# A change to a kernel

A Trainium2 kernel in raw Bass. Each change is traced through the code before it is run; then its result is given, and at the end why.

## The inputs

From the reference program:

~~~python
D_MODEL = 1024
BATCH = 1
SEQ = 256
DEPTH = 2
HEAD_DIM = 64
ATTN_WIDTH = D_MODEL // 2
N_Q_HEADS = ATTN_WIDTH // HEAD_DIM
N_KV_HEADS = 2
GQA_GROUP = N_Q_HEADS // N_KV_HEADS
KV_WIDTH = N_KV_HEADS * HEAD_DIM
WINDOW = 128
BLOCK = 128
N_BUCKETS = 32
MAX_DISTANCE = 128
SSM_GROUP_CH = 16
SSM_WIDTH = D_MODEL // 2
SSM_GROUPS = SSM_WIDTH // SSM_GROUP_CH
SSM_STATE = 64
DT_MIN = 1e-3
DT_MAX = 1e-1
N_BRANCHES = 2
IN_COLS = ATTN_WIDTH + 2 * KV_WIDTH + SSM_WIDTH + N_BRANCHES * D_MODEL
D_FF = 2816
N_EXPERTS = 8
TOP_K = 2
D_FF_EXPERT = 3584
N_DENSE = (DEPTH + 1) // 2
N_MOE = DEPTH // 2
PLE_DIM = 256
DEEPNORM_ALPHA = (2 * DEPTH) ** 0.25
DEEPNORM_BETA = (8 * DEPTH) ** -0.25
LN_EPS = 1e-5
NEG_INF = -1e30
kernel_name = "hybrid_swa_s5_moe_deepnorm"
~~~

The reference program's inputs, by name, type and shape:

~~~text
x: float32 [1, 256, 1024]
p: float32 [2, 1, 256, 256]
rel_bias: float32 [32, 8]
w_in: float32 [2, 1024, 3328]
attn_sinks: float32 [2, 8]
ssm_lambda_re: float32 [2, 32, 64]
ssm_lambda_im: float32 [2, 32, 64]
ssm_log_dt: float32 [2, 32]
ssm_b_re: float32 [2, 32, 64, 16]
ssm_b_im: float32 [2, 32, 64, 16]
ssm_c_re: float32 [2, 32, 16, 64]
ssm_c_im: float32 [2, 32, 16, 64]
ssm_d: float32 [2, 512]
w_glu: float32 [2, 512, 512]
b_glu: float32 [2, 512]
w_branch_attn: float32 [2, 512, 1024]
w_branch_ssm: float32 [2, 512, 1024]
w_out: float32 [2, 1024, 1024]
ln1_g: float32 [2, 1024]
ln1_b: float32 [2, 1024]
ffn_w_gate_up: float32 [1, 1024, 5632]
ffn_w_down: float32 [1, 2816, 1024]
moe_router: float32 [1, 1024, 8]
moe_w_gate_up: float32 [1, 8, 1024, 7168]
moe_w_down: float32 [1, 8, 3584, 1024]
ple_w_proj: float32 [2, 256, 1024]
ple_w_gate: float32 [2, 1024, 1024]
ln2_g: float32 [2, 1024]
ln2_b: float32 [2, 1024]
~~~

## The kernel

This version passes the check below. Parts that the changes do not touch are left out, as marked.

~~~python
from contextlib import ExitStack
import numpy as np
import concourse.bass as bass
from concourse import mybir
F32 = mybir.dt.float32
F32R = mybir.dt.float32r
I32 = mybir.dt.int32
U32 = mybir.dt.uint32
ALU = mybir.AluOpType
ACT = mybir.ActivationFunctionType
AX = mybir.AxisListType.X
P = 128
D = 1024
SEQ = 256
DEPTH = 2
KD = D // P
NB = SEQ // P
HEADS, HD, BUCKETS = 8, 64, 32
AW = 512
KA = AW // P
SG, SCH, SST = 32, 16, 64
CL = 4
NC = SEQ // CL
ST = SG * SST // P
DFF, DFE, NE, PLE = 2816, 3584, 8, 256
ALPHA = (2 * DEPTH) ** 0.25
EPS = 1e-5
NEG = -1e30
UNIT = 2048
RING = 6
SPLIT = 3
# ... lines 32 to 38 stand in the diff
FREED_BY = {22: 18, 23: 19, 24: 20, 25: 20, 26: 21, 27: 21}
DENSE_UNITS = 27
FFN_UNITS = 3 * FSTEPS
EXPERT_UNITS = 6 * ESTEPS
MOE_BASE = 2 * DENSE_UNITS + FFN_UNITS
SHORT_LAPS = ((0, 3), (23, 26))
LAYER_UNITS = DENSE_UNITS + FFN_UNITS
GEMM_GROUPS = 24
UNIT_OF_GROUP = {0: 0, 1: 1, 2: 2, 3: 3, 4: 4, 6: 5, 7: 6, 8: 7, 9: 8, 10: 9, 11: 10, 12: 11, 14: 12, 15: 13, 19: 15, 23: 17}
PLACE_IN_FULL = {5: 1, 13: 2, 16: 3, 17: 4, 18: 5, 20: 6, 21: 7, 22: 8}
LATE_HI = {12: "ring4", 13: "ring5", 14: "late", 15: "ring4", 16: "ring5", 17: "norm", 18: "ring4", 19: "late", 20: "ring5", 21: "ring4"}
EARLY_HI = {i: ("ring4", "ring5", "early")[i % 3] for i in range(11)} | {11: "turns"}
ROUNDS = ((0, range(8)), (1, range(4)), (1, range(4, 8)))
HI_PLACE = ({i: p for i, p in (EARLY_HI | LATE_HI).items() if i >= FIRST_SPLIT}, EARLY_HI | LATE_HI)
EARLY = 4
WARM = 6
GELU_C = 0.7978845608028654
BIAS_W = 3 * P
def constants():
    import math
    c = np.zeros((P, 4 * P + 8), np.float32)
    c[:, 0:P] = np.eye(P)
    c[:, P:2 * P] = np.arange(P)[None, :]
    c[:, 2 * P:3 * P] = np.arange(P)[:, None] < np.arange(P)[None, :]
    c[:, 3 * P:4 * P] = 1.0
    c[:, 4 * P:] = np.arange(8)[None, :]
    hot = np.zeros((BUCKETS + 1, BIAS_W), np.float32)
    for m in range(BIAS_W):
        dist = 2 * P - 1 - m
        if not 0 <= dist < P:
            hot[BUCKETS, m] = NEG
            continue
        half = BUCKETS // 2
        large = half + int(np.float32(np.log(np.float32(max(dist, 1)) / np.float32(half)))
                           / np.float32(math.log(128 / half)) * np.float32(BUCKETS - half))
        hot[dist if dist < half else min(large, BUCKETS - 1), m] = 1.0
    return c, hot
def program(nc, x, xT_in, pT_in, relb, hot_in, const_in, angles, bc_in,
            prep, w_in, w_glu, w_ba, w_bs, w_out, ln_in, w_gu, w_dn, router, moe_gu, moe_dn,
            w_pp, w_pg, bias_scratch, out):
    ctx = ExitStack()
    with ctx:
        BASE, END = 16512, 229344
        top = [0]
        def place(name, shape, dt=F32, at=None):
            n = int(np.prod(shape[1:]))
            if at is None:
                at = top[0]
                top[0] += -(-n // 8) * 8
                assert BASE + 4 * top[0] <= END, (name, top[0])
            return nc.alloc_sbuf_tensor_at(name, shape, dt, offset=BASE + 4 * at)
        def sem(name):
            return ctx.enter_context(nc.semaphore(name))
        ring = place("ring", [P, RING, UNIT])
        ringr = place("ring_split", [P, RING, UNIT], F32R, at=0)
        xa_at = top[0]
        xa = place("xa", [P, NB, D])
        xb_at = top[0]
        xb = place("xb", [P, NB, D])
        xbl = place("xbl", [P, NB, D], F32R, at=xb_at)
        lnp_at = top[0]
        lnp = place("lnp", [P, 2, D])
        cst = place("cst", [P, 4 * P + 8])
        small = place("small", [P, 48, 32])
        pT_at = top[0]
        pT = place("pT", [P, 2, SEQ])
        posm, comb = (place(n, [P, NB, 2 * NE + 8], at=pT_at + SEQ + i * 64) for i, n in enumerate(("posm", "comb")))
        xT_at = top[0]
        xT = place("xT", [P, KD, SEQ])
        rth, rtl = place("rth", [P, KD, 8], F32R), place("rtl", [P, KD, 8], F32R)
        npass = place("npass", [1, 8], I32)
        bias_at = top[0]
        bias = place("bias", [P, HEADS, SEQ])
        arena_at = top[0]
        ARENA = (END - BASE) // 4 - arena_at
        arena = place("arena", [P, ARENA // 8 * 8])
        GIN_AT, PROD_AT, CPOW_AT, SHIFTED_AT, TURNS_AT, RAW_AT = 7936, 12544, 16640, 20736, 24832, 26880
        LATE_AT = SHIFTED_AT
        xTh = place("xTh", [P, KD, SEQ], F32R, at=xT_at)
        xbh = place("xbh", [P, NB, D], F32R, at=lnp_at)
# ... lines 119 to 247 left out
        hi_ready, lo_ready = sem("unit_hi_ready"), sem("unit_lo_ready")
# ... lines 249 to 253 left out
        x0_hi, x0_lo = sem("input_hi_ready"), sem("input_lo_ready")
# ... lines 255 to 338 left out
        def is_split(l, i):
            return l == 1 or i >= FIRST_SPLIT
        def split_index(u):
            return u - PLAIN_UNITS
        def split_used(eng, u, laps=0):
            eng.wait_ge(unit_used, u + 1 + laps)
        def slot_free(eng, u):
# ... lines 346 to 352 left out
            elif i >= MIXER_UNITS:
                if l:
                    eng.wait_ge(lo_ready, split_index(u - RING) + 1)
# ... lines 356 to 391 left out
        def make_lo(eng, u, laps=0):
            eng.wait_ge(hi_ready, split_index(u) + 1 + laps * RING)
            hi, lo = parts(u)
            eng.tensor_tensor(lo, ring[:, ring_slot(u), :], hi.bitcast(F32), ALU.subtract).then_inc(lo_ready, 1)
# ... lines 396 to 512 left out
        def _(sp):
# ... lines 514 to 520 left out
            def load(u, src, slot):
                if not isinstance(u, int):
                    if in_moe[0]:
                        sp.wait_ge(lo_ready, u - RING + 1 - PLAIN_UNITS)
# ... lines 525 to 613 left out
        def _(pe):
# ... lines 615 to 683 left out
            for l in range(DEPTH):
# ... lines 685 to 689 left out
                def project(kind):
                    u, g = state["u"], state["g"]
                    split = is_split(*of_layer(u))
                    if split:
                        if l == 0:
                            pe.wait_ge(x0_lo, 1)
                        pe.wait_ge(lo_ready, split_index(u) + 1)
# ... lines 697 to 821 left out
                pe.wait_ge(lo_ready, split_index(u) + 1)
# ... lines 823 to 835 left out
                def branch(b, c, n):
                    v = u + 2 * (c // 4) + n
                    hi, lo = ((aTh, aTl), (gsh, gsl))[n]
                    if c % 4 == 0:
                        pe.wait_ge(lo_ready, split_index(v) + 1)
# ... lines 841 to 863 left out
                def by_token_halves(u, n, banks, hi, lo, before={}, first_block=None):
                    for i in range(n):
                        pe.wait_ge(lo_ready, split_index(u + i) + 1)
# ... lines 867 to 876 left out
                for i in range(4):
                    pe.wait_ge(lo_ready, split_index(u + i) + 1)
# ... lines 879 to 936 left out
                if l == 0:
                    def up(s, lap, par, free):
                        if free is not None:
                            pe.wait_ge(h_ready, free)
                        for o in range(2):
                            pe.wait_ge(lo_ready, split_index(s + o) + 1 + lap)
# ... lines 943 to 947 left out
                    def down(s, lap, par, ready, first=False, last=False):
                        pe.wait_ge(h_ready, ready)
                        pe.wait_ge(lo_ready, split_index(s) + 1 + lap)
# ... lines 951 to 987 left out
            def project(c, o, u, it, mid=None):
                n, w = units_of("g", c), 1 if c == CHUNKS - 1 else 2
                rows_ = KD // n
                for i in range(n):
                    if i == n // 2 and mid is not None:
                        mid()
                    pe.wait_ge(lo_ready, split_index(u + i) + 1 + it * EXPERT_UNITS)
# ... lines 995 to 1014 left out
            def down(i, u, it, mid=None):
# ... lines 1016 to 1018 left out
                for kk in range(2):
                    if kk and mid is not None:
                        mid()
                    pe.wait_ge(lo_ready, split_index(u) + 1 + it * EXPERT_UNITS)
# ... lines 1023 to 1337 left out
            def hidden_hi(i, y, e, p):
                act.activation(hidh[:, i % 2, :], slot_group(y, e, p)[:, :], ACT.Copy).then_inc(hT_ready, 1)
            def middle(it, e, p):
                lap = it * EXPERT_UNITS
                some_hi("g", 1, 2, 4, it), hidden_hi(0, 3, e, p), some_hi("d", 0, 0, 2, it)
                hidden_tanh(1, it, order[("g", 1)], lap)
                some_hi("u", 1, 0, 2, it)
                turned = slot_group(4, e, p)[:, 0:2 * P].rearrange("p (a b) -> p a b", a=2)
                act.activation(slotw[:], turned, ACT.Identity, accum_out=slot_gate).then_inc(spread_ready, 1)
                act.activation(spread[:], turned, ACT.Sign).then_inc(spread_ready, 1)
                act.wait_ge(spread_ready, 2 * it + 2)
                act.nop().then_inc(x_free[1], 1)
                some_hi("u", 1, 2, 4, it), hidden_hi(1, 5, e, p), some_hi("d", 1, 0, 2, it)
                some_hi("g", 2, 0, 4, it), hidden_hi(2, 6, e, p), some_hi("d", 2, 0, 2, it)
                hidden_tanh(2, it, order[("g", 2)], lap)
                some_hi("u", 2, 0, 4, it), hidden_hi(3, 7, e, p), some_hi("d", 3, 0, 2, it)
                some_hi("g", 3, 0, 2, it), some_hi("d", 4, 0, 1, it), hidden_hi(4, 8, e, p), some_hi("d", 4, 1, 2, it)
                hidden_tanh(3, it, order[("g", 3)], lap)
                some_hi("u", 3, 0, 2, it), some_hi("d", 5, 0, 1, it), hidden_hi(5, 9, e, p), some_hi("d", 5, 1, 2, it)
                make_hi(act, AHEAD_BASE, it * (EXPERT_UNITS // RING))
            def ending(e, p, second, last=False):
                lap = e * EXPERT_UNITS
                if last:
                    hidden_hi(ESTEPS - 1, 0, e, p)
                    some_hi("d", ESTEPS - 1, 1, 2, e, order_last)
                    ends = order_last
                else:
                    rows_hi(e, p, second)
                    some_hi("g", 0, 1, 4, e, order_ahead), hidden_hi(ESTEPS - 1, 0, e, p)
                    some_hi("d", ESTEPS - 1, 0, 2, e, order_ahead)
                    hidden_tanh(0, e + 1, order_ahead[("g", 0)], lap)
                    some_hi("u", 0, 0, 2, e, order_ahead)
                    ends = order_ahead
                for o in range(2):
                    if o == 0:
                        act.wait_ge(left_full, e + 1)
                    else:
                        split_used(act, ends[("d", ESTEPS - 1)] + 1, lap)
                    act.activation(yeh[:, o * 512:(o + 1) * 512], bank[2 + o][:, :], ACT.Copy, scale=slot_gate).then_inc(ye_hi, 1)
                if not last:
                    some_hi("u", 0, 2, 4, e, order_ahead), some_hi("g", 1, 0, 2, e + 1)
            some_hi("u", 0, 0, 2, 0, order_first)
            hidden_tanh(0, 0, order_first[("g", 0)], 0)
            some_hi("u", 0, 2, 4, 0, order_first), some_hi("g", 1, 0, 2, 0)
            middle(0, -1, 0)
            ending(0, 0, 1)
            middle(1, 0, 0)
            act.wait_ge(pass_ready, 1)
            pairs = act.value_load(npass[0:1, 0:1], min_val=NE // 2 - 1, max_val=NE - 1)
            with act.Fori(0, pairs) as pair:
                stage(pair + 1)
                with act.Fori(0, 2) as h:
                    e = 2 * pair + h + 1
                    ending(e, pair + 1, h)
                    middle(e + 1, e, pair + 1)
            ending(2 * pairs + 1, pairs, 0, True)
        @block.gpsimd
        def _(pool):
            c = Chain(pool, pool_step)
            pool.memset(zero, 0.0).then_inc(zero_ready, 1)
            c.link(pool.memset(half_neg, -0.5))
            def load_ln(n):
                if n:
                    pool.wait_ge(ln_used, 2 * n)
                pool.dma_start(lnp[:], ln_in[n]).then_inc(ln_dma, 16)
            def fill(*views):
                for v in views:
                    ins = pool.memset(v, 0.0)
                ins.then_inc(zeroed, 1)
            def zero_maps(l):
                fill(bpow.rearrange("p r a k c -> p (r a k c)"))
                fill(cpow.rearrange("p r a t c -> p (r a t c)"), c0[l].rearrange("p r a c -> p (r a c)"))
            def root(n):
                for b in range(NB):
                    pool.wait_ge(var_ready, NB * n + b + 1)
                    pool.tensor_tensor(norm_rstd[b], norm_veps[b], half_neg, ALU.pow).then_inc(rstd_ready, 1)
            fill(c0[0].rearrange("p r a c -> p (r a c)"))
            fill(cpow.rearrange("p r a t c -> p (r a t c)"))
            pool.wait_ge(zeroed, 2)
            pool.dma_start(pT[:], pT_in[0].rearrange("(k p) n -> p k n", p=P)).then_inc(pt_dma, 16)
# ... lines 1418 to 1423 stand in the diff
                    pool.wait_ge(zeroed, 3)
                    shift_inputs(pool.tensor_copy, g, (2, 3), shifted_ready[1])
                split_used(pool, l * LAYER_UNITS + 17)
                load_ln(2 * l)
                pool.wait_ge(pT_lo, l + 1)
                if l == 0:
                    root(0)
                    load_ln(1)
                    split_used(pool, MIXER_UNITS)
                    fill(shifted.rearrange("p a n -> p (a n)"))
                    pool.dma_start(pT[:], pT_in[1].rearrange("(k p) n -> p k n", p=P)).then_inc(pt_dma, 16)
                    pool.wait_ge(res_ready, 1)
                    zero_maps(1)
                    pool.wait_ge(zeroed, 5)
                    pool.wait_ge(raw_dma, 32)
                    temps = [xb[:, 0, 256 * i:256 * i + 256] for i in range(4)]
                    wide = (xb[:, 0, 0:512], xb[:, 0, 512:1024])
                    input_powers(pool, c.link, 1, wide, 8)
                    output_maps(pool, c.link, 1, temps)
                    output_powers(pool, c.link, 1, wide, 8, (0, 8))
                    pool.wait_ge(turns_used, 1)
                    make_turns(pool, c.link, temps[0:2], 1)
                    pool.nop().then_inc(turns_ready, 1)
                    root(1)
                else:
                    pool.dma_start(rt, router.rearrange("(k p) n -> p k n", p=P)).then_inc(rt_dma, 16)
                    root(2)
            pool.wait_ge(pass_ready, 1)
            pool.wait_ge(rows_done, 1)
            load_ln(3)
            for b in range(NB):
                pool.wait_ge(var_ready, 3 * NB + b + 1)
                pool.tensor_tensor(norm_rstd[b], norm_veps[b], half_neg, ALU.pow).then_inc(rstd_ready, 1)
        @block.vector
        def _(dve):
            c = Chain(dve, dve_step)
            link = c.link
            dve.wait_ge(angle_dma, 16)
            link(exp_accurate(dve, link, sm(DT), sm(LDT), sm(NR), sm(NI), sm(DEN)))
            dve.tensor_tensor(sm(RR), sm(LRE), sm(DT), ALU.mult).then_inc(decay_arg, 1)
            link(dve.tensor_tensor(sm(TH), sm(LIM), sm(DT), ALU.mult))
            link(dve.tensor_scalar(sm(K1), sm(TH), 0.15915494309189535, 12582912.0, ALU.mult, ALU.add))
            link(dve.tensor_scalar(sm(K1), sm(K1), -12582912.0, None, ALU.add))
            for part in (6.28125, 1.9340515136718750e-3, 1.2556659146e-06):
                link(dve.scalar_tensor_tensor(out=sm(TH), in0=sm(K1), scalar=-part, in1=sm(TH), op0=ALU.mult, op1=ALU.add))
            dve.tensor_scalar(sm(TH), sm(TH), -3.1415925, 3.1415925, ALU.max, ALU.min).then_inc(exp_in, 1)
            dve.wait_ge(exp_out, 2)
            link(dve.tensor_tensor(sm(CS), sm(SH), sm(SH), ALU.mult))
            link(dve.tensor_scalar(sm(CS), sm(CS), -2.0, 1.0, ALU.mult, ALU.add))
            dve.tensor_copy(sm(PWR), sm(CS))
            link(dve.tensor_copy(sm(PWI), sm(SN)))
            for j in range(7):
                a, b = sm(PWR + j), sm(PWI + j)
                dve.tensor_tensor(sm(K1), a, a, ALU.mult)
                dve.tensor_tensor(sm(K2), b, b, ALU.mult)
                link(dve.tensor_tensor(sm(PWI + j + 1), a, b, ALU.mult))
                dve.tensor_tensor(sm(PWR + j + 1), sm(K1), sm(K2), ALU.subtract)
                link(dve.tensor_scalar(sm(PWI + j + 1), sm(PWI + j + 1), 2.0, None, ALU.mult))
            dve.nop().then_inc(powers_ready, 1)
            dve.wait_ge(decay_ready, 1)
            link(dve.tensor_tensor(sm(R2), sm(RR), sm(RR), ALU.mult))
            dve.tensor_tensor(sm(LAR), sm(RR), sm(CS), ALU.mult)
            dve.tensor_tensor(sm(LAI), sm(RR), sm(SN), ALU.mult)
            dve.tensor_tensor(sm(LAR + 1), sm(R2), sm(PWR + 1), ALU.mult)
            dve.tensor_tensor(sm(LAI + 1), sm(R2), sm(PWI + 1), ALU.mult)
            link(dve.tensor_tensor(sm(RHO), sm(R2), sm(R2), ALU.mult))
            dve.tensor_tensor(sm(LAR + 3), sm(RHO), sm(PWR + 2), ALU.mult)
            dve.tensor_tensor(sm(LAI + 3), sm(RHO), sm(PWI + 2), ALU.mult)
            dve.tensor_tensor(sm(LAR + 2), sm(LAR + 1), sm(LAR), ALU.mult)
            dve.tensor_tensor(sm(LAI + 2), sm(LAR + 1), sm(LAI), ALU.mult)
            dve.tensor_tensor(sm(NR), sm(LAI + 1), sm(LAI), ALU.mult)
            link(dve.tensor_tensor(sm(NI), sm(LAI + 1), sm(LAR), ALU.mult))
            dve.tensor_tensor(sm(LAR + 2), sm(LAR + 2), sm(NR), ALU.subtract)
            link(dve.tensor_tensor(sm(LAI + 2), sm(LAI + 2), sm(NI), ALU.add))
            scratch_a, scratch_b = xb[:, 1, :], lg.rearrange("p a b -> p (a b)")
            dve.wait_ge(raw_dma, 16)
            dve.wait_ge(in_map_zeroed, 2)
            input_powers(dve, link, 0, (scratch_a, scratch_b), ST)
            link(dve.tensor_tensor(sm(NR), sm(RR), sm(CS), ALU.mult))
            link(dve.tensor_scalar(sm(NR), sm(NR), -1.0, None, ALU.add))
# ... lines 1504 to 1587 left out
            for l in range(DEPTH):
                G = l * GEMM_GROUPS
                def early_lo(i):
                    if is_split(l, i):
                        make_lo(dve, l * LAYER_UNITS + i)
# ... lines 1593 to 1622 left out
                        early_lo(between)
                    dve.tensor_tensor(prod[:, 0, :], vw[:, 2, :], co, ALU.mult)
                    dve.tensor_tensor(prod[:, 1, :], vw[:, 3, :], si, ALU.mult)
                    dve.tensor_tensor(prod[:, 2, :], vw[:, 2, :], si, ALU.mult)
                    link(dve.tensor_tensor(prod[:, 3, :], vw[:, 3, :], co, ALU.mult))
                    dve.tensor_tensor(xs[b][:, 0, :], prod[:, 0, :], prod[:, 1, :], ALU.subtract)
                    dve.tensor_tensor(xs[b][:, 1, :], prod[:, 2, :], prod[:, 3, :], ALU.add).then_inc(xs_ready, 1)
                    dve.wait_ge(xs_ready, n + 1)
                    if n == 1:
                        dve.nop().then_inc(turns_used, 1)
                def logits(r):
                    n, hs = ROUNDS[r]
                    w, o = len(hs), (1 - n) * P
                    dve.wait_ge(sc_full, 3 * l + r + 1)
                    if l == 0 and r == 0:
                        dve.wait_ge(bias_dma, 16)
                    if 3 * l + r >= 1:
                        dve.wait_ge(pt_full, 3 * l + r)
                    rows_ = lg8 if n == 0 else lg
                    for j in range(2):
                        src = bank[5 + j][:, :].rearrange("p (a n) -> p a n", a=4) if n == 0 else halves(5 + j)
                        ins = dve.tensor_tensor(rows_[:, j:w:2, :], src, bias[:, hs[0] + j:hs[0] + w:2, o:], ALU.add)
                    link(ins)
                    link(dve.tensor_reduce(mx[:, 0:w], rows_, AX, ALU.max))
                    sk = sink[:, 8 * l + hs[0]:8 * l + hs[0] + w]
                    link(dve.tensor_tensor(mx[:, 0:w], mx[:, 0:w], sk, ALU.max))
                    dve.tensor_tensor(esk[:, 0:w], sk, mx[:, 0:w], ALU.subtract).then_inc(soft_in, 1)
                    dve.tensor_scalar(neg_mx[:, 0:w], mx[:, 0:w], -1.0, None, ALU.mult).then_inc(soft_in, 1)
                def normalise(r):
                    n, hs = ROUNDS[r]
                    w = len(hs)
                    rows_ = lg8 if n == 0 else lg
                    dve.wait_ge(soft_exp, 2 * (3 * l + r + 1))
                    link(dve.tensor_tensor(den[:, 0:w], den[:, 0:w], esk[:, 0:w], ALU.add))
                    link(dve.reciprocal(den[:, 0:w], den[:, 0:w]))
                    dve.tensor_tensor(rows_, rows_, den[:, 0:w].unsqueeze(2).to_broadcast([P, w, rows_.shape[2]]),
                                      ALU.mult).then_inc(probs, 1)
                def skip_terms(b):
                    dve.wait_ge(y_full, 2 * l + b + 1)
                    for cc in range(2):
                        ch = 2 * b + cc
                        ins = dve.scalar_tensor_tensor(out=yT[:, ch, :], in0=uT[:, ch, :], scalar=sm_d[:, 4 * l + ch:4 * l + ch + 1],
                                                       in1=bank[4 if b == 0 else 2][:, cc * SEQ:(cc + 1) * SEQ], op0=ALU.mult, op1=ALU.add)
                    link(ins)
                def attended_lo(r):
                    n, hs = ROUNDS[r]
                    c, w = hs[0] // 2, len(hs) // 2
                    dve.wait_ge(a_ready, 3 * l + r + 1)
                    part = (slice(None), slice(c, c + w), slice(n * P, (n + 1) * P))
                    dve.tensor_tensor(aTl[part], bank[7][:, 0:w * P].rearrange("p (c n) -> p c n", c=w), aTh[part].bitcast(F32),
                                      ALU.subtract).then_inc(a_lo, 1)
                def gelu_in_half(b):
                    skip_terms(b)
                    y, a = yT[:, 2 * b:2 * b + 2, :], ga[:, 2 * b:2 * b + 2, :]
                    link(dve.tensor_tensor(a, y, y, ALU.mult))
                    link(dve.tensor_scalar(a, a, 0.044715, 1.0, ALU.mult, ALU.add))
                    dve.tensor_tensor(a, a, y, ALU.mult).then_inc(gelu_in, 1)
                def gelu_half(b):
                    y, a = yT[:, 2 * b:2 * b + 2, :], ga[:, 2 * b:2 * b + 2, :]
                    dve.wait_ge(gelu_th, 2 * l + b + 1)
                    dve.scalar_tensor_tensor(out=a, in0=a, scalar=1.0, in1=y, op0=ALU.add, op1=ALU.mult).then_inc(gelu_ready, 1)
                def gelu_lo(b):
                    dve.wait_ge(ga_hi, 2 * l + b + 1)
                    dve.scalar_tensor_tensor(out=gsl[:, 2 * b:2 * b + 2, :], in0=ga[:, 2 * b:2 * b + 2, :], scalar=0.5,
                                             in1=gsh[:, 2 * b:2 * b + 2, :].bitcast(F32), op0=ALU.mult, op1=ALU.subtract).then_inc(ga_lo, 1)
                def gated(b):
                    dve.wait_ge(glu_th, 4 * l + 2 * b + 2)
                    dve.scalar_tensor_tensor(out=sT[:, 2 * b:2 * b + 2, :], in0=uT[:, 2 * b:2 * b + 2, :], scalar=1.0,
                                             in1=ga[:, 2 * b:2 * b + 2, :], op0=ALU.add, op1=ALU.mult).then_inc(s_ready, 1)
                def gated_lo(b):
                    dve.wait_ge(s_hi, 2 * l + b + 1)
                    dve.scalar_tensor_tensor(out=gsl[:, 2 * b:2 * b + 2, :], in0=sT[:, 2 * b:2 * b + 2, :], scalar=0.25,
                                             in1=gsh[:, 2 * b:2 * b + 2, :].bitcast(F32), op0=ALU.mult, op1=ALU.subtract).then_inc(s_lo, 1)
                if l == 0:
                    temps = (prod[:, 0, :], prod[:, 1, :])
                    output_powers(dve, link, 0, (scratch_a[:, 0:512], scratch_b[:, 0:512]), 8, (0,))
                    dve.wait_ge(x0_hi, 1)
                    dve.tensor_tensor(xIl[:], xT[:], x0h[:].bitcast(F32), ALU.subtract).then_inc(x0_lo, 1)
                    scan_states(0), logits(0)
                    normalise(0), scan_states(1)
# ... lines 1703 to 1708 stand in the diff
                dve.wait_ge(gelu_in, 2 * l + 2)
                gelu_half(1), early_lo(12)
                dve.wait_ge(gelu_ready, 2 * (l + 1))
                gelu_lo(0), gelu_lo(1), attended_lo(1), logits(2), early_lo(13), normalise(2)
                if l == 1:
                    early_lo(14), gated(0), gated(1), early_lo(15)
                else:
                    gated(0), gated(1), early_lo(14)
                dve.wait_ge(s_ready, 2 * (l + 1))
                gated_lo(0), gated_lo(1)
                if l == 0:
                    early_lo(15)
                attended_lo(2), early_lo(16)
                def merged_lo(k):
                    dve.wait_ge(m_hi, KD * l + k + 1)
                    dve.tensor_tensor(mTl[:, k, :], mtmp[:, k % 2, 2, :], mTh[:, k, :].bitcast(F32), ALU.subtract).then_inc(m_lo, 1)
                for k in range(KD):
                    g = 16 + k
                    group_full(dve, l, g)
                    a, m = bank[g % 2], mtmp[:, k % 2]
                    link(dve.scalar_tensor_tensor(out=m[:, 0, :], in0=gth[:, k, :], scalar=1.0, in1=a[:, 0:SEQ],
                                                  op0=ALU.add, op1=ALU.mult))
                    link(dve.scalar_tensor_tensor(out=m[:, 1, :], in0=gth[:, KD + k, :], scalar=1.0, in1=a[:, SEQ:2 * SEQ],
                                                  op0=ALU.add, op1=ALU.mult))
                    dve.nop().then_inc(g_free[g % 2], 1)
                    dve.tensor_tensor(m[:, 2, :], m[:, 0, :], m[:, 1, :], ALU.add).then_inc(m_ready, 1)
                    if k:
                        merged_lo(k - 1)
                    if k == 1:
                        early_lo(17)
                    if k == 5:
                        early_lo(18)
                merged_lo(KD - 1)
                early_lo(19), early_lo(20), early_lo(21)
                if l == 0:
                    dve.wait_ge(x_dma, 16)
                link(dve.tensor_scalar(xa[:], xa[:], ALPHA, None, ALU.mult))
                U = l * LAYER_UNITS + MIXER_UNITS
                dve.wait_ge(pT_hi, l + 1)
                dve.tensor_tensor(pTl[:], pT[:], pTh[:].bitcast(F32), ALU.subtract).then_inc(pT_lo, 1)
                split_used(dve, U - 3)
                make_lo(dve, U), make_lo(dve, U + 1)
                def mixed(b):
                    if b == 0:
                        dve.wait_ge(o_full, 2 * l + 1)
                    else:
                        split_used(dve, U - 1)
                    for o in range(2):
                        part = xa[:, b, o * 512:(o + 1) * 512]
                        link(dve.scalar_tensor_tensor(out=part, in0=bank[OUT_BANKS[2 * b + o]][:, :], scalar=0.5, in1=part,
                                                      op0=ALU.mult, op1=ALU.add))
                layer_norm(2 * l, mixed, xa, xb)
                for i in range(4):
                    if l == 1 and i == 2:
                        dve.wait_ge(rt_hi, 1)
                        dve.tensor_tensor(rtl[:], rt, rth[:].bitcast(F32), ALU.subtract).then_inc(rt_lo, 1)
                    dve.wait_ge(xT_hi, 4 * l + i + 1)
                    b, q = i // 2, i % 2
                    part = (slice(None), slice(4 * q, 4 * q + 4), slice(b * P, (b + 1) * P))
                    dve.tensor_tensor(xTl[part], bank[OUT_BANKS[i]][:, :].rearrange("p (k n) -> p k n", k=4), xTh[part].bitcast(F32),
                                      ALU.subtract).then_inc(xT_lo, 1)
                make_lo(dve, U + 2), make_lo(dve, U + 3)
                if l == 0:
                    make_lo(dve, U + 4), make_lo(dve, U + 5), make_lo(dve, U + 6)
                    for b in (1, 0):
                        gated_input(0, b), add_residual(b)
                    dve.nop().then_inc(res_ready, 1)
                else:
                    route()
                    make_lo(dve, U + 4)
                    assign_slots()
                    first_picks()
                    make_lo(dve, U + 5)
                    for q in range(4):
                        dve.wait_ge(first_hi, q + 1)
                        dve.wait_ge(staged, q + 1)
                        dve.tensor_tensor(xgl[:, 2 * q:2 * q + 2, :], halves(GATHER_BANKS[q])[:, :, 0:P], xgh[:, 2 * q:2 * q + 2, :].bitcast(F32),
                                          ALU.subtract).then_inc(first_lo, 1)
                    make_lo(dve, U + 6)
                def hidden(i, par):
# ... lines 1789 to 1797 left out
                if l == 0:
                    V = U + 7
                    make_lo(dve, V), hidden(1, 0), make_lo(dve, V + 1), hidden_lo(1, 0), make_lo(dve, V + 2)
                    make_lo(dve, V + 3), hidden(2, 1), make_lo(dve, V + 4), hidden_lo(2, 1), make_lo(dve, V + 5)
                    V += 6
                    n0 = c.n
                    with dve.Fori(1, FSTEPS // 2) as m:
                        c.base, laps = (m - 1) * 2, m - 1
                        for t in range(2):
                            make_lo(dve, V + 3 * t, laps)
                            hidden(2 * m + 1 + t, t)
                            make_lo(dve, V + 3 * t + 1, laps)
                            hidden_lo(2 * m + 1 + t, t)
                            make_lo(dve, V + 3 * t + 2, laps)
                    c.base, c.n = 0, n0 + 2 * (FSTEPS // 2 - 1)
                    V += 6 * (FSTEPS // 2 - 1)
                    make_lo(dve, V), hidden(FSTEPS, 0), hidden_lo(FSTEPS, 0)
                    make_lo(dve, LAYER_UNITS)
# ... lines 1816 to 1830 left out
            def some_lo(kind, c, n0, n1, it, where=None):
                u = (order if where is None else where)[(kind, c)]
                for n in range(n0, n1):
                    make_lo(dve, u + n, it * (EXPERT_UNITS // RING))
# ... lines 1835 to 1865 left out
            def middle(it, second):
# ... lines 1867 to 1882 left out
                make_lo(dve, AHEAD_BASE, it * (EXPERT_UNITS // RING))
# ... lines 1884 to 1919 left out
            make_lo(dve, MOE_BASE + 2), make_lo(dve, MOE_BASE + 3)
# ... lines 1921 to 2025 left out
~~~

## The check

Each version is built for the chip and then run in the instruction-level simulator with its race detector on. The run must end, and the outputs must be finite and agree with the reference within bounds. A version can fail by a data race, a semaphore race, a deadlock, NaN or inf, wrong values, a read of memory that it has not written, or a refusal by the build. The simulator fills memory that was never written with NaN and refuses most reads of bytes that still belong to an earlier tile.

## Change 1, to the kernel above

~~~diff
--- before.py
+++ after.py
@@ -32,7 +32,7 @@
 FSTEPS = DFF // 256
 ESTEPS = DFE // 512
 MIXER_UNITS = 22
-FIRST_SPLIT = 9
+FIRST_SPLIT = 7
 PLAIN_UNITS = FIRST_SPLIT
 MIXER_RING = 4
 RING_ORDER = (2, 3, 0, 5, 1, 4)
@@ -1418,6 +1418,10 @@
             pool.wait_ge(decay_arg, 1)
             exp_accurate(pool, c.link, sm(RR), sm(RR), sm(NR), sm(NI), sm(DEN)).then_inc(decay_ready, 1)
             pool.wait_ge(decay_ready, 1)
+            pool.wait_ge(x0_lo, 1)
+            for i in range(FIRST_SPLIT, 9):
+                make_lo(pool, i)
+                pool.wait_ge(lo_ready, split_index(i) + 1)
             for l in range(DEPTH):
                 for g in range(2) if l else ():
                     pool.wait_ge(u_ready, 2 * l + g + 1)
@@ -1703,6 +1707,8 @@
                     output_powers(dve, link, 0, temps, 8, (8,))
                 else:
                     scan_states(0), early_lo(5), logits(0), early_lo(6), normalise(0), early_lo(7), scan_states(1, 8)
+                if l == 0:
+                    dve.wait_ge(lo_ready, split_index(9))
                 attended_lo(0), early_lo(9), logits(1), gelu_in_half(0), normalise(1), early_lo(10)
                 dve.wait_ge(gelu_in, 2 * l + 1)
                 gelu_half(0), gelu_in_half(1), early_lo(11)
~~~

### Trace

1. Hunks.
 - `FIRST_SPLIT` 9 -> 7: this also moves `PLAIN_UNITS`, `split_index`, `is_split` for layer 0 and `HI_PLACE[0]`.
 - Pool gains a wait on `x0_lo`, then `make_lo(pool, 7)` and `make_lo(pool, 8)`, each followed by a wait on `lo_ready`.
 - Vector gains, in layer 0 only, `dve.wait_ge(lo_ready, split_index(9))` before `attended_lo(0)`.

2. Numbers. `split_index(u)` becomes u-7: unit 7 -> 0, 8 -> 1, 9 -> 2, 10 -> 3. Every printed waiter uses `split_index` or `PLAIN_UNITS`, for example `sp.wait_ge(lo_ready, u - RING + 1 - PLAIN_UNITS)`, so all thresholds rise by two together. Two more increments of `lo_ready` must therefore arrive, for units 7 and 8.

3. Does any unit get zero or two lo parts? In layer 0 the Vector branch runs `scan_states(0), logits(0)` and `normalise(0), scan_states(1)`, with no early_lo(5..8). Its first call is `early_lo(9)`. Pool runs `range(7, 9)`, so it covers 7 and 8 once. In layer 1, `early_lo(5)`, (6), (7) and `scan_states(1, 8)` remain as before. Each unit gets exactly one.

4. Is `lo_ready` incremented from two engines without order? Pool's `make_lo(pool, 7)` takes it 0 -> 1, and `pool.wait_ge(lo_ready, 1)` follows. Unit 8 takes it 1 -> 2, and Pool waits for 2. Vector waits for `split_index(9)` = 2 before `early_lo(9)`, which makes 3. No Vector increment can stand in for Pool's. The added waits close the semaphore race that a second incrementing engine would open.

5. Operands on Pool. `make_lo` is a `tensor_tensor` subtract: in0 is `ring[:, ring_slot(u), :]`, in1 is hi viewed as F32, and the output is lo, with 2048 fp32 elements per partition. The named hi places and the ring are SBUF, and Pool already does tensor_tensor with fp32. The F32R output is the dtype Vector writes in the same function. GPSIMD must avoid PSUM, and no PSUM operand appears. The Trainium skill's cross-core warning concerns partitions written by another Q7 core; here each core handles its own partitions, and the two units are separated by a completion wait.

6. Can Pool deadlock? It waits `x0_lo` 1, which Vector raises after `dve.wait_ge(x0_hi, 1)`. Pool has already raised `decay_ready`, the result Vector needs earlier. Pool's next printed work in layer 0 was `split_used(pool, 17)`, so it had nothing due before unit 17. Before it come `fill(c0[0]...)`, `fill(cpow...)` and the first `pT` DMA, all issued before the new lines. Later maps for layer 1 still follow `res_ready`.

7. Can Vector's new wait hang? It needs lo of 7 and 8 on Pool, hence hi of 7 and 8 (`hi_ready` 1 and 2). These are made by lines left out. In layer 1 Vector takes lo 8 inside `scan_states(1, 8)`, before `attended_lo(0)`, so a Scalar stream with the same positions in both layers delivers hi 8 early enough. Whether layer 0 takes those positions is not printed.

8. PE: `project` for units 7 and 8 now waits `x0_lo` 1 and then `lo_ready` 1 or 2. Vector raises `x0_lo` before `scan_states(0)` and `logits(0)`, so the printed part holds no wait by Vector on groups 8 or 9 ahead of it. Lines 1504 to 1587 are left out.

9. Hi places. `EARLY_HI[7]` = "ring5" (7 % 3 = 1), `EARLY_HI[8]` = "early" (8 % 3 = 2). Previously layer 0 used 9 -> ring4, 10 -> ring5, 11 -> turns. So "early" is new in layer 0, and ring5 is taken once sooner. Does something of layer 0 still live in "early", such as Vector's scratch `xb[:, 1, :]`? The address and the free-wait of the place are left out, so no collision can be shown. Reuse of ring5 by unit 10 needs unit 7 used; `HI_PLACE` is filtered by `FIRST_SPLIT`, but the wait consuming it is unseen too.

10. Values: groups 8 and 9 change from plain to hi/lo products; `x0h` and `xIl` are both ready by `x0_lo`. Precision should stay within bounds.

11. Weighing: no certain fault appears in the printed lines. The riskiest new access is Scalar's write of unit 8's hi part into "early", which no printed line closes; a data race there is the main alternative. The riskiest printed change, the second incrementer of `lo_ready`, is closed by `dve.wait_ge(lo_ready, split_index(9))`. The forecast is a pass, with moderate confidence.

Verdict before the run: it passes the check (chance of passing: 60 in 100).

### Result

The version passed the check. It also gave the right result on a Trainium2 chip.

## Why change 1 passed

A near version deadlocked:

~~~text
DeadlockException: Deadlock detected!
simulate(): machine quiescent with 8 timeline(s) still parked — deadlock:
  Core 0: DVE waits for ACT, ACT waits for PE, PE waits for DVE.
  The program has branches, so an instruction said to be still to come may never run.
  Core 0: DVE is stuck at I-8725 (TensorTensor, kernel.py:1672): a_ready (Sem195) is 0 and must be >= 1. ACT I-6740 (Activation, kernel.py:1153) would add 1, but comes 3 instructions after I-6735, where ACT is stuck; 5 more instructions would add to it.
[cut]
~~~

From that version to this one:

~~~diff
--- before.py
+++ after.py
@@ -1419,4 +1419,8 @@
             exp_accurate(pool, c.link, sm(RR), sm(RR), sm(NR), sm(NI), sm(DEN)).then_inc(decay_ready, 1)
             pool.wait_ge(decay_ready, 1)
+            pool.wait_ge(x0_lo, 1)
+            for i in range(FIRST_SPLIT, 9):
+                make_lo(pool, i)
+                pool.wait_ge(lo_ready, split_index(i) + 1)
             for l in range(DEPTH):
                 for g in range(2) if l else ():
@@ -1704,4 +1708,6 @@
                 else:
                     scan_states(0), early_lo(5), logits(0), early_lo(6), normalise(0), early_lo(7), scan_states(1, 8)
+                if l == 0:
+                    dve.wait_ge(lo_ready, split_index(9))
                 attended_lo(0), early_lo(9), logits(1), gelu_in_half(0), normalise(1), early_lo(10)
                 dve.wait_ge(gelu_in, 2 * l + 1)
~~~

The change could most easily have broken through a missing lo part in layer 0. With `FIRST_SPLIT` at 7, units 7 and 8 are split, and PE's `project` waits for `lo_ready` at 1 and 2. Vector's first layer-0 call is `early_lo(9)`, placed after `attended_lo(0)`, which waits for `a_ready` at 1.

The near version has no producer for units 7 and 8. The message shows `a_ready` at 0, Vector stuck on it, ACT waiting for PE and PE for DVE. It does not name PE's wait; likely it is `pe.wait_ge(lo_ready, split_index(u) + 1)` for unit 7.

Pool's loop over 7 and 8 supplies both increments without waiting for `a_ready`, so the cycle opens.

The second hunk orders the two incrementers. Pool waits for 1, then 2; Vector waits for `split_index(9)` = 2 before adding the third. Without it, an increment by Vector might stand in for one of Pool's; no run shows that (not run). The deciding rule, from the code and the message: each split unit needs a lo producer that does not sit behind its own consumer.

The trace in hindsight. Steps 3 and 4 decided it: one lo part for each of units 7 and 8, and an ordered count 1, 2, 3. Steps 6 to 8 asked about deadlock but did not follow `a_ready` from Vector through ACT to PE, the cycle that the near version met.

Step 7 guessed at Scalar's positions, step 9 rested on the unprinted "early" place and its free-wait, and step 8 left lines 1504 to 1587 open. The simulator pass settles these for the checker: hi 7 and 8 arrive, and no race was reported on "early" or "ring5". It also settles step 10's forecast on values within the bounds. The right result on the chip is a separate observation.

To carry over. When a lowered threshold makes more units need a prepared part, check that every new unit has a producer placed ahead of any wait that depends on its consumer. If a second engine increments the same semaphore and one of its increments could stand in for one of the first engine's at a wait, check that they are ordered, as here by waits.
